# A change to a kernel

A Trainium2 kernel in Tile for eight cores. Each change is traced through the code before it is run; then its result is given, and at the end why.

## The inputs

From the reference program:

~~~python
D_MODEL = 1024
BATCH = 1
SEQ = 512
DEPTH = 1
CHUNK = 64
Q_BLOCK = 128
N_META = 16
SB_HEADS = 8
SB_HEAD_DIM = 64
GLA_HEADS = 4
GLA_HEAD_DK = 128
GLA_HEAD_DV = 256
GATE_RANK = 16
GATE_TAU = 16.0
D_FF = 2816
CONV_W = 3
N_BRANCHES = 2
EPS = 1e-6
SB_WIDTH = SB_HEADS * SB_HEAD_DIM
GLA_K_WIDTH = GLA_HEADS * GLA_HEAD_DK
GLA_V_WIDTH = GLA_HEADS * GLA_HEAD_DV
IN_WIDTHS = (SB_WIDTH, SB_WIDTH, SB_WIDTH, GLA_K_WIDTH, GLA_K_WIDTH, GLA_V_WIDTH, GLA_V_WIDTH, GATE_RANK, N_BRANCHES * D_MODEL)
IN_TOTAL = 3 * SB_WIDTH + 2 * GLA_K_WIDTH + 2 * GLA_V_WIDTH + GATE_RANK + N_BRANCHES * D_MODEL
kernel_name = "hybrid_stickbreak_gla_convffn_block"
_drawn_inputs = setup_float32
def setup_float32(seed: int = 0) -> dict:
    key = jax.random.key(0)
    ks = jax.random.split(key, 20)
    f32 = jnp.float32
    def nrm(k, shape, scale):
        return jax.random.normal(k, shape, f32) * scale
    def gain(k, n):
        return 1.0 + 0.02 * jax.random.normal(k, (DEPTH, n), f32)
    return {
        "x": nrm(ks[0], (BATCH, SEQ, D_MODEL), 1.0),
        "meta_tokens": nrm(ks[1], (N_META, D_MODEL), 1.0),
        "norm_mix_pre": gain(ks[2], D_MODEL),
        "w_in": nrm(ks[3], (DEPTH, D_MODEL, IN_TOTAL), D_MODEL ** -0.5),
        "w_gk_up": nrm(ks[4], (DEPTH, GATE_RANK, GLA_K_WIDTH), GATE_RANK ** -0.5),
        "b_gk": nrm(ks[5], (DEPTH, GLA_K_WIDTH), 0.1),
        "gla_head_norm": gain(ks[6], GLA_HEAD_DV),
        "w_sb_out": nrm(ks[7], (DEPTH, SB_WIDTH, D_MODEL), SB_WIDTH ** -0.5),
        "w_gla_out": nrm(ks[8], (DEPTH, GLA_V_WIDTH, D_MODEL), GLA_V_WIDTH ** -0.5),
        "w_o": nrm(ks[9], (DEPTH, D_MODEL, D_MODEL), D_MODEL ** -0.5),
        "norm_mix_post": gain(ks[10], D_MODEL),
        "norm_ffn_pre": gain(ks[11], D_MODEL),
        "w_ffn_up": nrm(ks[12], (DEPTH, D_MODEL, D_FF), D_MODEL ** -0.5),
        "w_ffn_gate": nrm(ks[13], (DEPTH, D_MODEL, D_FF), D_MODEL ** -0.5),
        "conv_w": nrm(ks[14], (DEPTH, CONV_W, D_FF), CONV_W ** -0.5),
        "conv_b": nrm(ks[15], (DEPTH, D_FF), 0.02),
        "w_ffn_down": nrm(ks[16], (DEPTH, D_FF, D_MODEL), D_FF ** -0.5),
        "norm_ffn_post": gain(ks[17], D_MODEL),
    }
def setup_float32(seed=0):
    import zlib
    import numpy as np
    out = dict(_drawn_inputs(seed))
    spreads = {}
    factors = {'gla_head_norm': 4.892,
     'norm_mix_post': 3.547,
     'norm_ffn_pre': 3.407,
     'conv_b': 4.79,
     'norm_ffn_post': 4.973}
    for name, (base, spread) in spreads.items():
        noise = np.random.default_rng([zlib.crc32(name.encode()), seed]).standard_normal(out[name].shape)
        drawn = base * np.exp(spread * noise) if base else spread * noise
        out[name] = __import__('jax').numpy.asarray(drawn.astype(out[name].dtype))
    for name, factor in factors.items():
        out[name] = (out[name] * factor).astype(out[name].dtype)
    return out
def setup_inputs():
    return {k: jnp.asarray(v).astype(jnp.bfloat16) for k, v in setup_float32(0).items()}
~~~

## The kernel

This version passes the check below. Parts that the changes do not touch are left out, as marked.

~~~python
from concourse import mybir, bass
from concourse.masks import make_identity
F = mybir.ActivationFunctionType
A = mybir.AluOpType
G = [list(range(8))]
ALL = ("core_a", "core_b", "hbm")
def input_shard_spec():
    return {
        "w_gk_up": (None, None, ("core_a", "core_b")),
        "b_gk": (None, ("core_a", "core_b")),
        "gla_head_norm": (None, "hbm"),
        "w_ffn_up": (None, None, ALL),
        "w_ffn_gate": (None, None, ALL),
        "conv_w": (None, None, ALL),
        "conv_b": (None, ALL),
    }
def kernel(tc, ins, outs):
    nc = tc.nc
    bf = mybir.dt.bfloat16
    f32 = mybir.dt.float32
    V, S, P, T = nc.vector, nc.scalar, nc.gpsimd, nc.tensor
    out = outs[0]
    x = ins["x"]
    HALF = [(0, 272), (272, 256)]
    EPS = 1e-6
    with tc.sbuf_pool(name="sb", bufs=1) as pool, tc.psum_pool(name="ps", bufs=1) as psum, nc.allow_low_precision(reason="gates are sent as bf16"), tc.manual_schedule(engines={mybir.EngineType.PE, mybir.EngineType.Activation, mybir.EngineType.DVE}):
        def sb(shape, dt, name, tag=None):
            return pool.tile(shape, dt, name=name, tag=tag or name)
        def ps(tag, n, shape=None, dt=None):
            return psum.tile(shape or [128, 512], dt or f32, name=tag, tag=tag, bufs=n)
        LNEXP = "natural_log_exp_and_others"
# ... lines 32 to 38 left out
        epsc = sb([128, 1], f32, "epsc")
# ... lines 40 to 42 left out
        ident = sb([128, 128], bf, "ident")
        make_identity(nc, ident[:])
        def warm(n, cols=512):
            w = ps("p", 5)
            for _ in range(n):
                T.matmul(w[:, 0:cols], lhsT=ones[:], rhs=onef[:, 0:cols], start=True, stop=True)
# ... lines 49 to 52 left out
        P.affine_select(out=negtri[:], in_=negone[:], pattern=[[-1, 128]], compare_op=A.is_ge, fill=0.0, base=0, channel_multiplier=1)
        smask = sb([128, 128], bf, "smask")
        P.memset(smask[:], 0.0)
        P.affine_select(out=smask[:], in_=smask[:], pattern=[[1, 128]], compare_op=A.is_ge, fill=-1e30, base=-1, channel_multiplier=-1)
        cmask = sb([128, 128], bf, "cmask")
        P.affine_select(out=cmask[:], in_=ones[:], pattern=[[1, 128]], compare_op=A.is_ge, fill=0.0, base=0, channel_multiplier=-1)
        pairm = sb([128, 2, 64], f32, "pairm")
        for a in range(2):
            for b in range(2):
                P.tensor_copy(pairm[64 * a:64 * a + 64, b, :], ident[64 * a:64 * a + 64, 64 * a:64 * a + 64])
        xt = [sb([128, 1024], bf, f"x{j}") for j in range(5)]
        nc.sync.dma_start(out=xt[0][16:128, :], in_=x[0, 0:112, :])
        S.dma_start(out=xt[0][0:16, :], in_=ins["meta_tokens"][:, :])
        S.dma_start(out=xt[4][0:16, :], in_=x[0, 496:512, :])
        for j in range(1, 4):
            nc.sync.dma_start(out=xt[j][:], in_=x[0, 128 * j - 16:128 * j + 112, :])
        gprow = sb([8, 128], bf, "gprow")
        vrow = sb([18, 128], bf, "vrow")
        S.dma_start(out=gprow[:], in_=ins["norm_mix_pre"][0].rearrange("(k p) -> k p", p=128))
        S.dma_start(out=vrow[16:17, :], in_=ins["b_gk"][0:1, :])
        nc.sync.dma_start(out=vrow[17:18, :], in_=ins["gla_head_norm"][0:1, :])
        win = ins["w_in"]
        groups = [("q", 64 * pid, 64), ("k", 512 + 64 * pid, 64), ("glr", 4608, 16), ("v", 1024 + 64 * pid, 64),
                  ("gv", 2560 + 128 * pid, 128), ("gk", 2048 + 128 * hid, 128), ("gq", 1536 + 128 * hid, 128),
# ... lines 77 to 79 left out
        for nm, off, n in groups:
# ... lines 81 to 83 left out
        for nm, off, n in groups:
# ... lines 85 to 90 left out
        for nm, off, n in groups:
# ... lines 92 to 94 left out
                xo = sb([66, 1024], bf, "xo")
# ... lines 96 to 104 left out
        for w, nm in ((wsb, "w_sb_out"), (wgl, "w_gla_out"), (wo, "w_o")):
            for i in range(4 if nm == "w_sb_out" else 8):
                nc.sync.dma_start(out=w[:, i, :], in_=ins[nm][0, 128 * i:128 * i + 128, :])
        wup = sb([128, 8, 352], bf, "wup")
        wga = sb([128, 8, 352], bf, "wga")
        for w, nm in ((wup, "w_ffn_up"), (wga, "w_ffn_gate")):
            for i in range(4):
                nc.sync.dma_start(out=w[:, 2 * i:2 * i + 2, :], in_=ins[nm][0, 256 * i:256 * i + 256, :].rearrange("(k p) c -> p k c", p=128))
        MT = [(0, 128), (128, 128), (256, 96)]
        crow = sb([12, 128], bf, "crow")
        P.memset(crow[:], 0.0)
        for m, (m0, mn) in enumerate(MT):
            nc.sync.dma_start(out=crow[4 * m:4 * m + 3, 0:mn], in_=ins["conv_w"][0, :, m0:m0 + mn])
            nc.sync.dma_start(out=crow[4 * m + 3:4 * m + 4, 0:mn], in_=ins["conv_b"][0:1, m0:m0 + mn])
        cw = sb([128, 3, 4], f32, "cw")
        gfp = sb([128, 512], bf, "gfp")
        for hf in range(2):
            nc.sync.dma_start(out=gfp[64 * hf:64 * hf + 64, :], in_=ins["norm_ffn_post"][0:1, 512 * hf:512 * hf + 512].broadcast_to([64, 512]))
        wd = [[], [], []]
        wsrc = ins["w_ffn_down"][0].rearrange("(r q) c -> q r c", q=352)
        wd2tag = ["x0", "x1", "x2", "x3", "x4", "w_gq", "w_gk", "w_gr"]
        def load_wd(m, rows, first=None):
            m0, mn = MT[m]
            for r in rows:
                t = sb([128, 1024], bf, f"wd{m}_{r}", wd2tag[r] if m == 2 else None)
                wd[m].append(t)
                if first is not None and r == rows[0]:
                    first(t)
                for c in range(2):
                    nc.sync.dma_start(out=t[0:mn, 512 * c:512 * c + 512], in_=wsrc[m0:m0 + mn, r, 512 * c:512 * c + 512])
        load_wd(0, range(8))
        load_wd(1, range(5))
        pvc = ps("z", 3, [128, 512], bf)
        T.transpose(pvc[:, 0:8], gprow[:], ident[0:8, 0:8])
        g_pre = sb([128, 8], f32, "g_pre")
        hnT = sb([128, 8, 528], bf, "hnT")
# ... lines 141 to 144 left out
        COL = {0: 0, 4: 1, 1: 2, 2: 3, 3: 4}
        dgs = {}
        pts = {}
        def kn(j):
            return 128 if j < 4 else 16
        def sqA(j):
            S.activation(junk[:], xt[j][:], F.Square, accum_out=ssq[:, COL[j]:COL[j] + 1])
        def sqV(j):
            n = kn(j)
            V.scalar_tensor_tensor(junk2[0:n, :], xt[j][0:n, :], 1.0, xt[j][0:n, :], A.mult, A.mult, accum_out=ssq[0:n, COL[j]:COL[j] + 1])
        def rstd(a, b):
            S.activation(lg[:, a:b], ssq[:, a:b], F.Ln, scale=1.0 / 1024, bias=epsc[:])
            S.activation(rs[:, a:b], lg[:, a:b], F.Exp, scale=-0.5)
        def diag(j):
            n = kn(j)
            dgs[j] = sb([128, 128], bf, f"dg{j}")
            V.tensor_scalar(dgs[j][0:n, 0:n], ident[0:n, 0:n], rs[0:n, COL[j]:COL[j] + 1], None, A.mult)
        def tr(j):
            n = kn(j)
            pts[j] = []
            for hf in range(2):
                pt = ps("p", 5)
                pts[j].append(pt)
                for k in range(4):
                    T.matmul(pt[:, 128 * k:128 * k + n], lhsT=xt[j][0:n, 128 * (4 * hf + k):128 * (4 * hf + k) + 128], rhs=dgs[j][0:n, 0:n], start=True, stop=True)
        def evac(j, hf, eng):
            n = kn(j)
            pt = pts[j][hf]
            if eng is V:
                V.tensor_tensor(hnT[:, 4 * hf:4 * hf + 4, 128 * j:128 * j + n], pt[:].rearrange("p (k t) -> p k t", k=4)[:, :, 0:n],
                                g_pre[:, 4 * hf:4 * hf + 4].unsqueeze(2).broadcast_to([128, 4, n]), A.mult)
            else:
                for k in range(4):
                    S.activation(hnT[:, 4 * hf + k, 128 * j:128 * j + n], pt[:, 128 * k:128 * k + n], F.Identity, scale=g_pre[:, 4 * hf + k:4 * hf + k + 1])
# ... lines 179 to 181 left out
        V.tensor_copy(g_pre[:], pvc[:, 0:8])
# ... lines 183 to 213 left out
        HALFG = [(14, 258), (272, 256)]
        def proj(nm, hf, m=128, halves=HALF):
            t0, tn = halves[hf]
            pt = ps("p", 5)
            for k in range(8):
                T.matmul(pt[0:m, 0:tn], lhsT=wsl[nm][:, k, 0:m], rhs=hnT[:, k, t0:t0 + tn], start=(k == 0), stop=(k == 7))
            return pt, t0, tn
        qT = sb([64, 528], bf, "qT")
        kT = sb([64, 528], bf, "kT")
        for hf in range(2):
# ... lines 224 to 233 left out
        vcol = sb([128, 18], f32, "vcol")
        pvc = ps("z", 3, [128, 512], bf)
        T.transpose(pvc[:, 0:18], vrow[:], ident[0:18, 0:18])
        V.tensor_copy(vcol[:], pvc[:, 0:18])
        g_post, g_fpre, ghn = vcol[:, 0:8], vcol[:, 8:16], vcol[:, 17:18]
        nbgk = sb([128, 1], f32, "nbgk")
        V.tensor_scalar(nbgk[:], vcol[:, 16:17], -1.0, None, A.mult)
        vt = sb([128, 5, 192], bf, "vt")
        def vproj(js):
            pt = ps("p", 5)
            for u, j in enumerate(js):
                n = kn(j)
                for k in range(8):
                    T.matmul(pt[0:n, 192 * u:192 * u + 192], lhsT=hnT[:, k, 128 * j:128 * j + n], rhs=wsl["v"][:, k, :], start=(k == 0), stop=(k == 7))
            return pt, js
        def vevac(a):
            pt, js = a
            n = kn(js[0])
            V.tensor_copy(vt[0:n, js[0]:js[0] + len(js), :], pt[0:n, 0:192 * len(js)].rearrange("p (u c) -> p u c", u=len(js)))
        v01 = vproj((0, 1))
        sp = sb([128, 528], f32, "sp")
        for t0, tn in HALF:
# ... lines 256 to 260 left out
        ZP = [(0, 0, 512, 0, 0), (1, 128, 400, 1, 0), (0, 512, 16, 1, 400), (2, 256, 272, 2, 0), (3, 384, 144, 2, 272), (4, 512, 16, 2, 416)]
        BW = [512, 416, 416]
        spz = sb([128, 3, 512], bf, "spz")
        wz = sb([128, 3, 512], bf, "wz")
# ... lines 265 to 278 left out
        C = sb([128, 528], f32, "C")
# ... lines 280 to 284 left out
        D = sb([128, 528], f32, "D")
# ... lines 286 to 294 left out
        S.preload_act_table_set(LNEXP)
# ... lines 296 to 303 left out
        for hf in range(2):
            pt, t0, tn = proj("gk", hf)
            V.tensor_tensor(kt[:, t0:t0 + tn], pt[:, 0:tn], ek[:, t0:t0 + tn], A.mult)
        for b in range(3):
# ... lines 308 to 323 left out
        for hf in range(2):
# ... lines 325 to 327 left out
        grs = []
        def srmul(hf):
            pt, t0, tn = grs[hf]
            V.tensor_tensor(sr[:, t0:t0 + tn], sr[:, t0:t0 + tn], pt[:, 0:tn], A.mult)
        def sigm(name, pt, tn, outs_):
            e = sb([128, 272], f32, name)
            S.activation(e[:, 0:tn], pt[:, 0:tn], F.Exp, scale=-1.0)
            S.activation(e[:, 0:tn], e[:, 0:tn], F.Ln, bias=1.0)
            for o_, i_ in outs_(e):
                S.activation(o_, i_, F.Exp, scale=-1.0)
        for hf in range(2):
# ... lines 339 to 346 left out
        sbs = sb([128, 8, 66], bf, "sbs")
        po = [ps("z", 3) for _ in HALF]
        for hi_, (t0, tn) in enumerate(HALF):
# ... lines 350 to 356 left out
        pa = ps("p", 5)
        pa4 = ps("p", 5)
# ... lines 359 to 364 left out
        U = sb([128, 4, 128], f32, "U")
        Tb = sb([128, 4, 128], bf, "Tb")
        V.tensor_copy(U[:, 0, :], pb[:, 0:128])
        att = sb([128, 5, 128], bf, "att")
        srmul(0)
        for c in range(4):
# ... lines 371 to 373 left out
            if c == 2:
                V.tensor_tensor(att[:, 0:4, :], pa[:].rearrange("p (a b) -> p a b", a=4), cmask[:].unsqueeze(1).broadcast_to([128, 4, 128]), A.mult)
                V.tensor_tensor(att[0:16, 4, 0:16], pa4[0:16, 0:16], cmask[0:16, 0:16], A.mult)
        srmul(1)
        xoT = sb([128, 8, 66], bf, "xoT")
        pxo = ps("p", 5, [128, 8, 66], bf)
        for k in range(8):
            T.transpose(pxo[:, k, :], xo[:, 128 * k:128 * k + 128], ident[0:66, 0:66])
        V.tensor_copy(sbs[:, 0:4, 0:64], po[0][:, 16:272].rearrange("p (r t) -> p r t", r=4))
        V.tensor_copy(sbs[:, 4:8, 0:64], po[1][:, 0:256].rearrange("p (r t) -> p r t", r=4))
        V.tensor_copy(sbs[:, :, 64:66], po[0][:, 14:16].unsqueeze(1).broadcast_to([128, 8, 2]))
        grx = sb([128, 8, 132], bf, "grx")
        srx = sb([128, 8, 66], bf, "srx")
        orx = sb([128, 8, 66], bf, "orx")
        qs = sb([16, 8, 66], bf, "qs")
        qrx = sb([16, 8, 66], bf, "qrx")
        c16 = sb([16, 128], bf, "c16")
        P.memset(c16[:], 1.0 / 16)
        PAT = "R P S F -> S P R F"
        gts = sb([128, 8, 132], bf, "gts")
# ... lines 394 to 397 left out
        def gate(gi, nm, hf):
            pt, t0, tn = proj(nm, hf, halves=HALFG)
            def rest():
                g4 = gts[:, 4 * hf:4 * hf + 4, 66 * gi:66 * gi + 64]
                if hf == 0:
                    sigm(f"e{nm}0", pt, tn, lambda e: [(g4, e[:, 2:258].rearrange("p (r t) -> p r t", r=4)), (gts[:, :, 66 * gi + 64:66 * gi + 66], e[:, 0:2].unsqueeze(1).broadcast_to([128, 8, 2]))])
                else:
                    sigm(f"e{nm}1", pt, tn, lambda e: [(g4, e[:, 0:256].rearrange("p (r t) -> p r t", r=4))])
            return rest
        def omm(hf):
            t0, tn = HALF[hf]
            poo = ps("p", 5)
            poos[hf] = poo
            for st in range(2):
                for j in range(st, 5):
                    n = kn(j)
                    lo, hi = max(128 * j, t0), min(128 * j + n, t0 + tn)
                    if lo >= hi:
                        continue
                    if st == 0:
                        T.matmul(poo[:, lo - t0:hi - t0], lhsT=vt[0:n, j, 64:192], rhs=att[0:n, j, lo - 128 * j:hi - 128 * j], start=(lo == t0), stop=False, skip_group_check=True)
                    else:
                        T.matmul(poo[:, lo - t0:hi - t0], lhsT=Tb[:, j - 1, :], rhs=qt[:, lo:hi], start=False, stop=False, skip_group_check=True)
        def osquare(hf):
            t0, tn = HALF[hf]
            x0 = 14 if hf == 0 else 0
            S.activation(osq[:, t0 + x0:t0 + tn], poos[hf][:, x0:tn], F.Square)
        def oscale(hf):
            t0, tn = HALF[hf]
            x0 = 16 if hf == 0 else 0
            V.scalar_tensor_tensor(os_[:, 4 * hf:4 * hf + 4, 0:64], poos[hf][:, x0:x0 + 256].rearrange("p (r t) -> p r t", r=4), ghn, sr[:, t0 + x0:t0 + x0 + 256].rearrange("p (r t) -> p r t", r=4), A.mult, A.mult)
            if hf == 0:
                V.scalar_tensor_tensor(hal[:], poos[hf][:, 14:16], ghn, sr[:, 14:16], A.mult, A.mult)
                V.tensor_copy(os_[:, :, 64:66], hal[:].unsqueeze(1).broadcast_to([128, 8, 2]))
        def ossq(hf):
            t0, tn = HALF[hf]
            x0 = 14 if hf == 0 else 0
            pss = ps("z", 3)
            T.matmul(pss[0:16, x0:tn], lhsT=ones[:, 0:16], rhs=osq[:, t0 + x0:t0 + tn], start=True, stop=True)
            x0 = 16 if hf == 0 else 0
            if hf == 0:
                V.tensor_copy(qs[:, :, 64:66], pss[0:16, 14:16].unsqueeze(1).broadcast_to([16, 8, 2]))
            V.tensor_copy(qs[:, 4 * hf:4 * hf + 4, 0:64], pss[0:16, x0:x0 + 256].rearrange("p (r t) -> p r t", r=4))
        with tc.collective(replica_groups=G, shared_outs=[srx[:], orx[:], grx[:], qrx[:]], sems=4) as cc:
            cc.remote_dma_broadcast_einops(srx[:], sbs[:], remote_sem=cc.sems[0], rearrange=PAT)
            gsA = gate(0, "gs", 0)
            omm(0)
# ... lines 445 to 447 left out
            gsB = gate(0, "gs", 1)
            gsA()
            ossq(0)
            ossq(1)
            cc.remote_dma_broadcast_einops(qrx[:], qs[:], remote_sem=cc.sems[3], rearrange=PAT)
            oscale(0)
            oscale(1)
            cc.remote_dma_broadcast_einops(orx[:], os_[:], remote_sem=cc.sems[1], rearrange=PAT)
            ggA = gate(1, "gg", 0)
            gsB()
            ggB = gate(1, "gg", 1)
            V.tensor_copy(xoT[:], pxo[:])
            ggA()
            cc.wait_inc(cc.sems[0], 16, acquire=[srx[:]])
            cc.wait_inc(cc.sems[3], 16, acquire=[qrx[:]])
            cc.wait_inc(cc.sems[1], 16, acquire=[orx[:]])
            sbx = sb([128, 4, 66], bf, "sbx")
            s2 = srx[:].rearrange("p (h b) t -> p b h t", b=2)
# ... lines 466 to 476 left out
            cc.remote_dma_broadcast_einops(grx[:], gts[:], remote_sem=cc.sems[2], rearrange=PAT)
            cc.wait_inc(cc.sems[2], 16, acquire=[grx[:]])
        mp = sb([128, 8, 66], bf, "mp", "osq")
        psb = [ps("z", 3) for _ in range(2)]
        on = sb([128, 8, 66], bf, "on", "kt")
        V.tensor_tensor(on[:].rearrange("p (h b) t -> p h b t", b=2), orx[:].rearrange("p (h b) t -> p h b t", b=2), rsh[:].unsqueeze(2).broadcast_to([128, 4, 2, 66]), A.mult)
        pgl = [ps("p", 5) for _ in range(2)]
        for hf in range(2):
# ... lines 485 to 488 left out
        pcw = ps("z", 3, [128, 512], bf)
        T.transpose(pcw[:, 0:12], crow[:], ident[0:12, 0:12])
        V.tensor_copy(cw[:].rearrange("p a b -> p (a b)"), pcw[:, 0:12])
        ysb = sb([128, 8, 66], bf, "ysb")
        ygl = sb([128, 8, 66], bf, "ygl")
        for hf in range(2):
            S.activation(ysb[:, 4 * hf:4 * hf + 4, :], psb[hf][:, 0:264].rearrange("p (a b) -> p a b", a=4), F.Copy)
            for m in range(4):
# ... lines 497 to 500 left out
        for hf in range(2):
            sl = slice(4 * hf, 4 * hf + 4)
            V.tensor_tensor(ysb[:, sl, :], ysb[:, sl, :], grx[:, sl, 0:66], A.mult)
            V.tensor_tensor(ygl[:, sl, :], ygl[:, sl, :], grx[:, sl, 66:132], A.mult)
# ... lines 505 to 508 left out
        for kh in range(2):
            for hf in range(2):
# ... lines 511 to 514 left out
                if kh == 1:
                    v4 = pmx[hf][:, 0:264].rearrange("p (a b) -> p a b", a=4)
                    S.activation(msq[:, 4 * hf:4 * hf + 4, :], v4, F.Square)
                    V.tensor_tensor(mg[:, 4 * hf:4 * hf + 4, :], v4, g_post[:, 4 * hf:4 * hf + 4].unsqueeze(2).broadcast_to([128, 4, 66]), A.mult)
        def chan_rstd(sq, eps, nm):
            pr = ps("z", 3)
            for k in range(8):
                T.matmul(pr[:, 0:66], lhsT=ones[:], rhs=sq[:, k, :], start=(k == 0), stop=(k == 7))
            ln = sb([128, 66], f32, "ln" + nm)
            rr = sb([128, 66], bf, "rr" + nm)
            S.activation(ln[:], pr[:, 0:66], F.Ln, scale=1.0 / 1024, bias=eps[:])
            S.activation(rr[:], ln[:], F.Exp, scale=-0.5)
            return rr
        r1 = chan_rstd(msq, epsc, "a")
        warm(6)
        h1 = sb([128, 8, 66], bf, "h1", "qt")
        hg = sb([128, 8, 66], bf, "hg")
        hsq = sb([128, 8, 66], bf, "hsq", "kT")
        for hf in range(2):
# ... lines 534 to 537 left out
        r2 = chan_rstd(hsq, epsc, "b")
        for hf in range(2):
            sl = slice(4 * hf, 4 * hf + 4)
            V.tensor_tensor(hg[:, sl, :], h1[:, sl, :], g_fpre[:, sl].unsqueeze(2).broadcast_to([128, 4, 66]), A.mult)
        hs = [sb([128, 4, 64], bf, f"hs{i}") for i in range(2)]
        hh = sb([128, 8, 2], bf, "hh")
        for hf in range(2):
            sl = slice(4 * hf, 4 * hf + 4)
            V.tensor_tensor(hs[hf][:], hg[:, sl, 0:64], r2[:, 0:64].unsqueeze(1).broadcast_to([128, 4, 64]), A.mult)
        V.tensor_tensor(hh[:], hg[:, :, 64:66], r2[:, 64:66].unsqueeze(1).broadcast_to([128, 8, 2]), A.mult)
        load_wd(1, range(5, 8), lambda t: V.tensor_copy(t[0:1, 0:1], hs[1][0:1, 0, 0:1]))
        load_wd(2, range(8))
        hrx = [sb([128, 8, 4, 64], bf, f"hrx{i}", ["wz", "hrx1"][i]) for i in range(2)]
        with tc.collective(replica_groups=G, shared_outs=[hrx[0][:], hrx[1][:]], sems=2) as cc:
            for hf in range(2):
                cc.remote_dma_broadcast_einops(hrx[hf][:].rearrange("p r k t -> p r (k t)"), hs[hf][:].rearrange("p k t -> p (k t)"), remote_sem=cc.sems[hf], repeat="R p f -> S p R f")
            for hf in range(2):
                cc.wait_inc(cc.sems[hf], 16, acquire=[hrx[hf][:]])
        S.preload_act_table(F.Gelu_apprx_tanh)
        warm(5)
        pht = ps("z", 3, [128, 512], bf)
        for k in range(8):
            hf = k // 4
            T.transpose(pht[64 * hf:64 * hf + 64, 128 * (k % 4):128 * (k % 4) + 128], h1[:, k, 0:64], ident[:])
        h1t = sb([128, 512], bf, "h1t")
        V.tensor_copy(h1t[:], pht[:])
        phal = ps("z", 3)
        for m, (m0, mn) in enumerate(MT):
# ... lines 566 to 568 left out
        arx = [sb([128, 8, 64], bf, f"arx{m}") for m in range(3)]
# ... lines 570 to 572 left out
        for m, (m0, mn) in enumerate(MT):
# ... lines 574 to 577 left out
        def mmF(pt, w, m, ks):
            m0, mn = MT[m]
            for k in ks:
                T.matmul(pt[0:mn, :].rearrange("p (r t) -> p r t", r=8), lhsT=w[:, k, m0:m0 + mn], rhs=hrx[k // 4][:, :, k % 4, :], start=(k == 0), stop=(k == 7), skip_group_check=True)
        def conv(m, pu):
            mn = MT[m][1]
            y = sb([128, 512], f32, "y", ["sp", "C", "D"][m])
            S.activation(y[0:mn, :], pu[0:mn, :], F.Identity, scale=cw[0:mn, m, 2:3], bias=cw[0:mn, m, 3:4])
            V.scalar_tensor_tensor(y[0:mn, 1:512], pu[0:mn, 0:511], cw[0:mn, m, 1:2], y[0:mn, 1:512], A.mult, A.add)
            V.scalar_tensor_tensor(y[0:mn, 2:512], pu[0:mn, 0:510], cw[0:mn, m, 0:1], y[0:mn, 2:512], A.mult, A.add)
            V.tensor_tensor(y[0:mn, 0:2], y[0:mn, 0:2], hc[0:mn, m, :], A.add)
            return y
        def gelu(m, y):
            mn = MT[m][1]
            ges[m] = sb([128, 512], f32, "ge", ["eq", "ek", "sr"][m])
            S.activation(ges[m][0:mn, :], y[0:mn, :], F.Gelu_apprx_tanh)
        with tc.collective(replica_groups=G, shared_outs=[a[:] for a in arx], sems=3) as cc:
            def fin(m):
                mn = MT[m][1]
                V.tensor_tensor(acs[m][0:mn].rearrange("p r t -> p (r t)"), ges[m][0:mn, :], pgs[m][0:mn, :], A.mult)
                cc.remote_dma_broadcast_einops(arx[m][:], acs[m][:], remote_sem=cc.sems[m], rearrange=PAT)
            pus = [ps("p", 5) for _ in range(3)]
            mmF(pus[0], wup, 0, range(4))
            mmF(pus[1], wup, 1, range(4))
# ... lines 602 to 607 left out
            mmF(pus[2], wup, 2, range(8))
# ... lines 609 to 616 left out
            for m in range(3):
                cc.wait_inc(cc.sems[m], 16, acquire=[arx[m][:]])
        pd = ps("z", 3)
        nmm = 0
        for m, (m0, mn) in enumerate(MT):
            for r in range(8):
                for hf in range(2):
                    T.matmul(pd[64 * hf:64 * hf + 64, :], lhsT=arx[m][0:mn, r, :], rhs=wd[m][r][0:mn, 512 * hf:512 * hf + 512], start=(m == 0 and r == 0), stop=(m == 2 and r == 7), skip_group_check=True)
        jk = sb([128, 512], bf, "jk")
        fss = sb([128, 1], f32, "fss")
        S.activation(jk[:], pd[:], F.Square, accum_out=fss[:])
        fg = sb([128, 512], f32, "fg")
        V.tensor_tensor(fg[:], pd[:], gfp[:], A.mult)
        ppr = ps("z", 3)
        T.matmul(ppr[:, 0:1], lhsT=pairm[:].rearrange("p a b -> p (a b)"), rhs=fss[:], start=True, stop=True)
        fl = sb([128, 1], f32, "fl")
        fr = sb([128, 1], f32, "fr")
        S.activation(fl[:], ppr[:, 0:1], F.Ln, scale=1.0 / 1024, bias=epsc[:])
        S.activation(fr[:], fl[:], F.Exp, scale=-0.5)
        fo = [sb([128, 256], bf, f"fo{i}") for i in range(2)]
        frx = [sb([128, 8, 256], bf, f"frx{i}", ["hnT", "y4"][i]) for i in range(2)]
        with tc.collective(replica_groups=G, shared_outs=[a[:] for a in frx], sems=2) as cc:
            for i in range(2):
                sl = slice(256 * i, 256 * i + 256)
                V.scalar_tensor_tensor(fo[i][:], fg[:, sl], fr[:], h1t[:, sl], A.mult, A.add)
                cc.remote_dma_broadcast_einops(frx[i][:], fo[i][:], remote_sem=cc.sems[i], repeat="R p f -> S p R f")
            for i in range(2):
                cc.wait_inc(cc.sems[i], 16, acquire=[frx[i][:]])
                for hf in range(2):
                    q = nc.sync if hf == 0 else S
                    q.dma_start(out=out[0, :, 512 * hf + 256 * i:512 * hf + 256 * i + 256].rearrange("(r t) c -> t r c", r=8), in_=frx[i][64 * hf:64 * hf + 64, :, :])
~~~

## The check

Each version is built for the chip and then run in the instruction-level simulator with its race detector on. The run must end, and the outputs must be finite and agree with the reference within bounds. A version can fail by a data race, a semaphore race, a deadlock, NaN or inf, wrong values, a read of memory that it has not written, or a refusal by the build. The simulator fills memory that was never written with NaN and refuses most reads of bytes that still belong to an earlier tile. Tile gives a tile its slot at its first write; tiles of one tag take their slots in the order in which the code first writes them, while other ready work may be reordered; a deadlock over slots is found when the kernel is built.

## Change 1, to the kernel above

~~~diff
--- before.py
+++ after.py
@@ -23,7 +23,7 @@
     x = ins["x"]
     HALF = [(0, 272), (272, 256)]
     EPS = 1e-6
-    with tc.sbuf_pool(name="sb", bufs=1) as pool, tc.psum_pool(name="ps", bufs=1) as psum, nc.allow_low_precision(reason="gates are sent as bf16"), tc.manual_schedule(engines={mybir.EngineType.PE, mybir.EngineType.Activation, mybir.EngineType.DVE}):
+    with tc.sbuf_pool(name="sb", bufs=1) as pool, tc.psum_pool(name="ps", bufs=1) as psum, nc.allow_low_precision(reason="gates are sent as bf16"), tc.manual_schedule(engines={mybir.EngineType.PE, mybir.EngineType.Activation, mybir.EngineType.DVE, mybir.EngineType.SP}):
         def sb(shape, dt, name, tag=None):
             return pool.tile(shape, dt, name=name, tag=tag or name)
         def ps(tag, n, shape=None, dt=None):
@@ -56,21 +56,21 @@
         P.affine_select(out=smask[:], in_=smask[:], pattern=[[1, 128]], compare_op=A.is_ge, fill=-1e30, base=-1, channel_multiplier=-1)
         cmask = sb([128, 128], bf, "cmask")
         P.affine_select(out=cmask[:], in_=ones[:], pattern=[[1, 128]], compare_op=A.is_ge, fill=0.0, base=0, channel_multiplier=-1)
-        pairm = sb([128, 2, 64], f32, "pairm")
-        for a in range(2):
-            for b in range(2):
-                P.tensor_copy(pairm[64 * a:64 * a + 64, b, :], ident[64 * a:64 * a + 64, 64 * a:64 * a + 64])
+        quad = sb([128, 4, 32], f32, "quad")
+        for a in range(4):
+            for b in range(4):
+                P.tensor_copy(quad[32 * a:32 * a + 32, b, :], ident[32 * a:32 * a + 32, 32 * a:32 * a + 32])
         xt = [sb([128, 1024], bf, f"x{j}") for j in range(5)]
         nc.sync.dma_start(out=xt[0][16:128, :], in_=x[0, 0:112, :])
         S.dma_start(out=xt[0][0:16, :], in_=ins["meta_tokens"][:, :])
         S.dma_start(out=xt[4][0:16, :], in_=x[0, 496:512, :])
         for j in range(1, 4):
             nc.sync.dma_start(out=xt[j][:], in_=x[0, 128 * j - 16:128 * j + 112, :])
-        gprow = sb([8, 128], bf, "gprow")
-        vrow = sb([18, 128], bf, "vrow")
-        S.dma_start(out=gprow[:], in_=ins["norm_mix_pre"][0].rearrange("(k p) -> k p", p=128))
-        S.dma_start(out=vrow[16:17, :], in_=ins["b_gk"][0:1, :])
-        nc.sync.dma_start(out=vrow[17:18, :], in_=ins["gla_head_norm"][0:1, :])
+        gprow = sb([10, 128], bf, "gprow")
+        vrow = sb([16, 128], bf, "vrow")
+        S.dma_start(out=gprow[0:8, :], in_=ins["norm_mix_pre"][0].rearrange("(k p) -> k p", p=128))
+        S.dma_start(out=gprow[8:9, :], in_=ins["b_gk"][0:1, :])
+        S.dma_start(out=gprow[9:10, :], in_=ins["gla_head_norm"][0:1, :])
         win = ins["w_in"]
         groups = [("q", 64 * pid, 64), ("k", 512 + 64 * pid, 64), ("glr", 4608, 16), ("v", 1024 + 64 * pid, 64),
                   ("gv", 2560 + 128 * pid, 128), ("gk", 2048 + 128 * hid, 128), ("gq", 1536 + 128 * hid, 128),
@@ -117,9 +117,9 @@
             nc.sync.dma_start(out=crow[4 * m:4 * m + 3, 0:mn], in_=ins["conv_w"][0, :, m0:m0 + mn])
             nc.sync.dma_start(out=crow[4 * m + 3:4 * m + 4, 0:mn], in_=ins["conv_b"][0:1, m0:m0 + mn])
         cw = sb([128, 3, 4], f32, "cw")
-        gfp = sb([128, 512], bf, "gfp")
-        for hf in range(2):
-            nc.sync.dma_start(out=gfp[64 * hf:64 * hf + 64, :], in_=ins["norm_ffn_post"][0:1, 512 * hf:512 * hf + 512].broadcast_to([64, 512]))
+        gfp = sb([128, 256], bf, "gfp")
+        for q in range(4):
+            nc.sync.dma_start(out=gfp[32 * q:32 * q + 32, :], in_=ins["norm_ffn_post"][0:1, 256 * q:256 * q + 256].broadcast_to([32, 256]))
         wd = [[], [], []]
         wsrc = ins["w_ffn_down"][0].rearrange("(r q) c -> q r c", q=352)
         wd2tag = ["x0", "x1", "x2", "x3", "x4", "w_gq", "w_gk", "w_gr"]
@@ -135,8 +135,8 @@
         load_wd(0, range(8))
         load_wd(1, range(5))
         pvc = ps("z", 3, [128, 512], bf)
-        T.transpose(pvc[:, 0:8], gprow[:], ident[0:8, 0:8])
-        g_pre = sb([128, 8], f32, "g_pre")
+        T.transpose(pvc[:, 0:10], gprow[:], ident[0:10, 0:10])
+        g_pre = sb([128, 10], f32, "g_pre")
         hnT = sb([128, 8, 528], bf, "hnT")
         lg = sb([128, 5], f32, "lg")
         rs = sb([128, 5], f32, "rs")
@@ -179,7 +179,7 @@
         sqV(4)
         sqA(0)
         rstd(0, 1)
-        V.tensor_copy(g_pre[:], pvc[:, 0:8])
+        V.tensor_copy(g_pre[:], pvc[:, 0:10])
         diag(0)
         tr(0)
         warm(2)
@@ -212,10 +212,12 @@
         evac(3, 0, S)
         evac(3, 1, V)
         HALFG = [(14, 258), (272, 256)]
-        def proj(nm, hf, m=128, halves=HALF):
+        def proj(nm, hf, m=128, halves=HALF, between=None):
             t0, tn = halves[hf]
             pt = ps("p", 5)
             for k in range(8):
+                if k == 5 and between is not None:
+                    between()
                 T.matmul(pt[0:m, 0:tn], lhsT=wsl[nm][:, k, 0:m], rhs=hnT[:, k, t0:t0 + tn], start=(k == 0), stop=(k == 7))
             return pt, t0, tn
         qT = sb([64, 528], bf, "qT")
@@ -231,13 +233,9 @@
                 T.matmul(pgr[32 * i:32 * i + 16, 0:132], lhsT=wsl["glr"][:, k, 0:16], rhs=hnT[:, k, 132 * i:132 * i + 132], start=(k == 0), stop=(k == 7), tile_position=(0, 32 * i))
         for i in range(4):
             V.tensor_copy(glr[:, 132 * i:132 * i + 132], pgr[32 * i:32 * i + 16, 0:132])
-        vcol = sb([128, 18], f32, "vcol")
-        pvc = ps("z", 3, [128, 512], bf)
-        T.transpose(pvc[:, 0:18], vrow[:], ident[0:18, 0:18])
-        V.tensor_copy(vcol[:], pvc[:, 0:18])
-        g_post, g_fpre, ghn = vcol[:, 0:8], vcol[:, 8:16], vcol[:, 17:18]
+        ghn = g_pre[:, 9:10]
         nbgk = sb([128, 1], f32, "nbgk")
-        V.tensor_scalar(nbgk[:], vcol[:, 16:17], -1.0, None, A.mult)
+        V.tensor_scalar(nbgk[:], g_pre[:, 8:9], -1.0, None, A.mult)
         vt = sb([128, 5, 192], bf, "vt")
         def vproj(js):
             pt = ps("p", 5)
@@ -292,6 +290,14 @@
         v4 = vproj((4,))
         vevac(v23)
         vevac(v4)
+        xoT = sb([128, 8, 66], bf, "xoT")
+        pxo = ps("p", 5, [128, 8, 66], bf)
+        for k in range(8):
+            T.transpose(pxo[:, k, :], xo[:, 128 * k:128 * k + 128], ident[0:66, 0:66])
+        vcol = sb([128, 16], f32, "vcol")
+        pvc = ps("p", 5, [128, 512], bf)
+        T.transpose(pvc[:, 0:16], vrow[:], ident[0:16, 0:16])
+        g_post, g_fpre = vcol[:, 0:8], vcol[:, 8:16]
         S.preload_act_table_set(LNEXP)
         eq = sb([128, 528], f32, "eq")
         ek = sb([128, 528], f32, "ek")
@@ -304,6 +310,9 @@
         for hf in range(2):
             pt, t0, tn = proj("gk", hf)
             V.tensor_tensor(kt[:, t0:t0 + tn], pt[:, 0:tn], ek[:, t0:t0 + tn], A.mult)
+            if hf == 0:
+                V.tensor_copy(vcol[:], pvc[:, 0:16])
+                V.tensor_copy(xoT[:], pxo[:])
         for b in range(3):
             for (j, q0, n, bb, o) in ZP:
                 if bb != b:
@@ -355,7 +364,7 @@
                 for cg in range(2):
                     T.matmul(po[hi_][64 * cg:64 * cg + 64, lo - t0:hi - t0], lhsT=vt[0:kk, j, 0:64], rhs=wz[0:kk, b, o + lo - q0:o + hi - q0], start=(lo == t0 and j == 0), stop=False, skip_group_check=True)
         pa = ps("p", 5)
-        pa4 = ps("p", 5)
+        pa4 = ps("z", 3)
         for j in range(5):
             n = kn(j)
             T.matmul((pa[0:n, 128 * j:128 * j + n] if j < 4 else pa4[0:n, 0:n]), lhsT=kt[:, 128 * j:128 * j + n], rhs=qt[:, 128 * j:128 * j + n], start=True, stop=True, skip_group_check=True)
@@ -364,25 +373,18 @@
             T.matmul(pb[:, 128 * c:128 * c + 128], lhsT=ktok[:, c, :], rhs=vt[:, c, 64:192], start=True, stop=True, skip_group_check=True)
         U = sb([128, 4, 128], f32, "U")
         Tb = sb([128, 4, 128], bf, "Tb")
+        att = sb([128, 5, 128], bf, "att")
+        V.tensor_tensor(att[:, 0:4, :], pa[:].rearrange("p (a b) -> p a b", a=4), cmask[:].unsqueeze(1).broadcast_to([128, 4, 128]), A.mult)
+        V.tensor_tensor(att[0:16, 4, 0:16], pa4[0:16, 0:16], cmask[0:16, 0:16], A.mult)
         V.tensor_copy(U[:, 0, :], pb[:, 0:128])
-        att = sb([128, 5, 128], bf, "att")
-        srmul(0)
         for c in range(4):
             if c > 0:
                 V.scalar_tensor_tensor(U[:, c, :], U[:, c - 1, :], en[:, c - 1:c], pb[:, 128 * c:128 * c + 128], A.mult, A.add)
             S.activation(Tb[:, c, :], U[:, c, :], F.Identity, scale=en[:, c:c + 1])
-            if c == 2:
-                V.tensor_tensor(att[:, 0:4, :], pa[:].rearrange("p (a b) -> p a b", a=4), cmask[:].unsqueeze(1).broadcast_to([128, 4, 128]), A.mult)
-                V.tensor_tensor(att[0:16, 4, 0:16], pa4[0:16, 0:16], cmask[0:16, 0:16], A.mult)
+        srmul(0)
         srmul(1)
-        xoT = sb([128, 8, 66], bf, "xoT")
-        pxo = ps("p", 5, [128, 8, 66], bf)
-        for k in range(8):
-            T.transpose(pxo[:, k, :], xo[:, 128 * k:128 * k + 128], ident[0:66, 0:66])
-        V.tensor_copy(sbs[:, 0:4, 0:64], po[0][:, 16:272].rearrange("p (r t) -> p r t", r=4))
-        V.tensor_copy(sbs[:, 4:8, 0:64], po[1][:, 0:256].rearrange("p (r t) -> p r t", r=4))
-        V.tensor_copy(sbs[:, :, 64:66], po[0][:, 14:16].unsqueeze(1).broadcast_to([128, 8, 2]))
-        grx = sb([128, 8, 132], bf, "grx")
+        grx = sb([128, 8, 66], bf, "grx")
+        g2rx = sb([128, 8, 66], bf, "g2rx")
         srx = sb([128, 8, 66], bf, "srx")
         orx = sb([128, 8, 66], bf, "orx")
         qs = sb([16, 8, 66], bf, "qs")
@@ -390,17 +392,19 @@
         c16 = sb([16, 128], bf, "c16")
         P.memset(c16[:], 1.0 / 16)
         PAT = "R P S F -> S P R F"
-        gts = sb([128, 8, 132], bf, "gts")
+        gts = sb([128, 8, 66], bf, "gts")
+        gts2 = sb([128, 8, 66], bf, "gts2")
         os_ = sb([128, 8, 66], bf, "os")
         osq = sb([128, 528], bf, "osq")
         hal = sb([128, 2], f32, "hal")
         poos = [None, None]
-        def gate(gi, nm, hf):
-            pt, t0, tn = proj(nm, hf, halves=HALFG)
+        def gate(gi, nm, hf, between=None):
+            pt, t0, tn = proj(nm, hf, halves=HALFG, between=between)
+            dst = (gts, gts2)[gi]
             def rest():
-                g4 = gts[:, 4 * hf:4 * hf + 4, 66 * gi:66 * gi + 64]
+                g4 = dst[:, 4 * hf:4 * hf + 4, 0:64]
                 if hf == 0:
-                    sigm(f"e{nm}0", pt, tn, lambda e: [(g4, e[:, 2:258].rearrange("p (r t) -> p r t", r=4)), (gts[:, :, 66 * gi + 64:66 * gi + 66], e[:, 0:2].unsqueeze(1).broadcast_to([128, 8, 2]))])
+                    sigm(f"e{nm}0", pt, tn, lambda e: [(g4, e[:, 2:258].rearrange("p (r t) -> p r t", r=4)), (dst[:, :, 64:66], e[:, 0:2].unsqueeze(1).broadcast_to([128, 8, 2]))])
                 else:
                     sigm(f"e{nm}1", pt, tn, lambda e: [(g4, e[:, 0:256].rearrange("p (r t) -> p r t", r=4))])
             return rest
@@ -438,29 +442,34 @@
             if hf == 0:
                 V.tensor_copy(qs[:, :, 64:66], pss[0:16, 14:16].unsqueeze(1).broadcast_to([16, 8, 2]))
             V.tensor_copy(qs[:, 4 * hf:4 * hf + 4, 0:64], pss[0:16, x0:x0 + 256].rearrange("p (r t) -> p r t", r=4))
-        with tc.collective(replica_groups=G, shared_outs=[srx[:], orx[:], grx[:], qrx[:]], sems=4) as cc:
-            cc.remote_dma_broadcast_einops(srx[:], sbs[:], remote_sem=cc.sems[0], rearrange=PAT)
+        with tc.collective(replica_groups=G, shared_outs=[srx[:], orx[:], grx[:], qrx[:], g2rx[:]], sems=5) as cc:
             gsA = gate(0, "gs", 0)
+            gsB = gate(0, "gs", 1)
             omm(0)
             omm(1)
             osquare(0)
             osquare(1)
-            gsB = gate(0, "gs", 1)
             gsA()
-            ossq(0)
-            ossq(1)
+            V.tensor_copy(sbs[:, 0:4, 0:64], po[0][:, 16:272].rearrange("p (r t) -> p r t", r=4))
+            V.tensor_copy(sbs[:, 4:8, 0:64], po[1][:, 0:256].rearrange("p (r t) -> p r t", r=4))
+            V.tensor_copy(sbs[:, :, 64:66], po[0][:, 14:16].unsqueeze(1).broadcast_to([128, 8, 2]))
+            cc.remote_dma_broadcast_einops(srx[:], sbs[:], remote_sem=cc.sems[0], rearrange=PAT)
+            oscale(0)
+            def between():
+                ossq(0)
+                ossq(1)
+            ggA = gate(1, "gg", 0, between)
+            oscale(1)
             cc.remote_dma_broadcast_einops(qrx[:], qs[:], remote_sem=cc.sems[3], rearrange=PAT)
-            oscale(0)
-            oscale(1)
             cc.remote_dma_broadcast_einops(orx[:], os_[:], remote_sem=cc.sems[1], rearrange=PAT)
-            ggA = gate(1, "gg", 0)
             gsB()
-            ggB = gate(1, "gg", 1)
-            V.tensor_copy(xoT[:], pxo[:])
-            ggA()
+            cc.remote_dma_broadcast_einops(grx[:], gts[:], remote_sem=cc.sems[2], rearrange=PAT)
             cc.wait_inc(cc.sems[0], 16, acquire=[srx[:]])
             cc.wait_inc(cc.sems[3], 16, acquire=[qrx[:]])
             cc.wait_inc(cc.sems[1], 16, acquire=[orx[:]])
+            cc.wait_inc(cc.sems[2], 16, acquire=[grx[:]])
+            ggB = gate(1, "gg", 1)
+            ggA()
             sbx = sb([128, 4, 66], bf, "sbx")
             s2 = srx[:].rearrange("p (h b) t -> p b h t", b=2)
             V.tensor_copy(sbx[0:64], s2[0:64, 0])
@@ -474,8 +483,8 @@
             S.activation(lnh[:], phs[:, 0:264], F.Ln, scale=1.0 / 256, bias=epsc[:])
             S.activation(rsh[:].rearrange("p a b -> p (a b)"), lnh[:], F.Exp, scale=-0.5)
             ggB()
-            cc.remote_dma_broadcast_einops(grx[:], gts[:], remote_sem=cc.sems[2], rearrange=PAT)
-            cc.wait_inc(cc.sems[2], 16, acquire=[grx[:]])
+            cc.remote_dma_broadcast_einops(g2rx[:], gts2[:], remote_sem=cc.sems[4], rearrange=PAT)
+            cc.wait_inc(cc.sems[4], 16, acquire=[g2rx[:]])
         mp = sb([128, 8, 66], bf, "mp", "osq")
         psb = [ps("z", 3) for _ in range(2)]
         on = sb([128, 8, 66], bf, "on", "kt")
@@ -486,13 +495,11 @@
                 mb = 4 * hf + m
                 for k in range(4):
                     T.matmul(psb[hf][:, 66 * m:66 * m + 66], lhsT=wsb[:, k, 128 * mb:128 * mb + 128], rhs=sbx[:, k, :], start=(k == 0), stop=(k == 3), skip_group_check=True)
-        pcw = ps("z", 3, [128, 512], bf)
-        T.transpose(pcw[:, 0:12], crow[:], ident[0:12, 0:12])
-        V.tensor_copy(cw[:].rearrange("p a b -> p (a b)"), pcw[:, 0:12])
         ysb = sb([128, 8, 66], bf, "ysb")
         ygl = sb([128, 8, 66], bf, "ygl")
         for hf in range(2):
             S.activation(ysb[:, 4 * hf:4 * hf + 4, :], psb[hf][:, 0:264].rearrange("p (a b) -> p a b", a=4), F.Copy)
+            V.tensor_tensor(ysb[:, 4 * hf:4 * hf + 4, :], ysb[:, 4 * hf:4 * hf + 4, :], grx[:, 4 * hf:4 * hf + 4, :], A.mult)
             for m in range(4):
                 mb = 4 * hf + m
                 for k in range(8):
@@ -500,8 +507,7 @@
             S.activation(ygl[:, 4 * hf:4 * hf + 4, :], pgl[hf][:, 0:264].rearrange("p (a b) -> p a b", a=4), F.Copy)
         for hf in range(2):
             sl = slice(4 * hf, 4 * hf + 4)
-            V.tensor_tensor(ysb[:, sl, :], ysb[:, sl, :], grx[:, sl, 0:66], A.mult)
-            V.tensor_tensor(ygl[:, sl, :], ygl[:, sl, :], grx[:, sl, 66:132], A.mult)
+            V.tensor_tensor(ygl[:, sl, :], ygl[:, sl, :], g2rx[:, sl, :], A.mult)
             V.tensor_tensor(mp[:, sl, :], ysb[:, sl, :], ygl[:, sl, :], A.add)
         pmx = [ps("p", 5) for _ in range(2)]
         msq = sb([128, 8, 66], bf, "msq", "qT")
@@ -539,28 +545,33 @@
         for hf in range(2):
             sl = slice(4 * hf, 4 * hf + 4)
             V.tensor_tensor(hg[:, sl, :], h1[:, sl, :], g_fpre[:, sl].unsqueeze(2).broadcast_to([128, 4, 66]), A.mult)
-        hs = [sb([128, 4, 64], bf, f"hs{i}") for i in range(2)]
+        hs = [sb([128, 2, 64], bf, f"hs{i}") for i in range(4)]
         hh = sb([128, 8, 2], bf, "hh")
-        for hf in range(2):
-            sl = slice(4 * hf, 4 * hf + 4)
-            V.tensor_tensor(hs[hf][:], hg[:, sl, 0:64], r2[:, 0:64].unsqueeze(1).broadcast_to([128, 4, 64]), A.mult)
+        for i in range(4):
+            V.tensor_tensor(hs[i][:], hg[:, 2 * i:2 * i + 2, 0:64], r2[:, 0:64].unsqueeze(1).broadcast_to([128, 2, 64]), A.mult)
         V.tensor_tensor(hh[:], hg[:, :, 64:66], r2[:, 64:66].unsqueeze(1).broadcast_to([128, 8, 2]), A.mult)
-        load_wd(1, range(5, 8), lambda t: V.tensor_copy(t[0:1, 0:1], hs[1][0:1, 0, 0:1]))
+        load_wd(1, range(5, 8), lambda t: V.tensor_copy(t[0:1, 0:1], hs[3][0:1, 0, 0:1]))
         load_wd(2, range(8))
-        hrx = [sb([128, 8, 4, 64], bf, f"hrx{i}", ["wz", "hrx1"][i]) for i in range(2)]
-        with tc.collective(replica_groups=G, shared_outs=[hrx[0][:], hrx[1][:]], sems=2) as cc:
-            for hf in range(2):
-                cc.remote_dma_broadcast_einops(hrx[hf][:].rearrange("p r k t -> p r (k t)"), hs[hf][:].rearrange("p k t -> p (k t)"), remote_sem=cc.sems[hf], repeat="R p f -> S p R f")
-            for hf in range(2):
-                cc.wait_inc(cc.sems[hf], 16, acquire=[hrx[hf][:]])
+        hrx = [sb([128, 8, 2, 64], bf, f"hrx{i}") for i in range(4)]
+        with tc.collective(replica_groups=G, shared_outs=[a[:] for a in hrx], sems=4) as cc:
+            for i in range(4):
+                cc.remote_dma_broadcast_einops(hrx[i][:].rearrange("p r k t -> p r (k t)"), hs[i][:].rearrange("p k t -> p (k t)"), remote_sem=cc.sems[i], repeat="R p f -> S p R f")
+            for i in range(4):
+                cc.wait_inc(cc.sems[i], 16, acquire=[hrx[i][:]])
         S.preload_act_table(F.Gelu_apprx_tanh)
         warm(5)
-        pht = ps("z", 3, [128, 512], bf)
-        for k in range(8):
-            hf = k // 4
-            T.transpose(pht[64 * hf:64 * hf + 64, 128 * (k % 4):128 * (k % 4) + 128], h1[:, k, 0:64], ident[:])
-        h1t = sb([128, 512], bf, "h1t")
-        V.tensor_copy(h1t[:], pht[:])
+        h1t = []
+        for g in range(2):
+            pht = ps("z", 3, [128, 256], bf)
+            for k in range(8):
+                q = k // 2
+                T.transpose(pht[32 * q:32 * q + 32, 128 * (k % 2):128 * (k % 2) + 128], h1[:, k, 32 * g:32 * g + 32], ident[:], tile_position=(0, 32 * q))
+            h1t.append((sb([128, 256], bf, f"h1t{g}"), pht))
+        for t, pht in h1t:
+            V.tensor_copy(t[:], pht[:])
+        pcw = ps("z", 3, [128, 512], bf)
+        T.transpose(pcw[:, 0:12], crow[:], ident[0:12, 0:12])
+        V.tensor_copy(cw[:].rearrange("p a b -> p (a b)"), pcw[:, 0:12])
         phal = ps("z", 3)
         for m, (m0, mn) in enumerate(MT):
             for k in range(8):
@@ -578,7 +589,7 @@
         def mmF(pt, w, m, ks):
             m0, mn = MT[m]
             for k in ks:
-                T.matmul(pt[0:mn, :].rearrange("p (r t) -> p r t", r=8), lhsT=w[:, k, m0:m0 + mn], rhs=hrx[k // 4][:, :, k % 4, :], start=(k == 0), stop=(k == 7), skip_group_check=True)
+                T.matmul(pt[0:mn, :].rearrange("p (r t) -> p r t", r=8), lhsT=w[:, k, m0:m0 + mn], rhs=hrx[k // 2][:, :, k % 2, :], start=(k == 0), stop=(k == 7), skip_group_check=True)
         def conv(m, pu):
             mn = MT[m][1]
             y = sb([128, 512], f32, "y", ["sp", "C", "D"][m])
@@ -597,15 +608,17 @@
                 V.tensor_tensor(acs[m][0:mn].rearrange("p r t -> p (r t)"), ges[m][0:mn, :], pgs[m][0:mn, :], A.mult)
                 cc.remote_dma_broadcast_einops(arx[m][:], acs[m][:], remote_sem=cc.sems[m], rearrange=PAT)
             pus = [ps("p", 5) for _ in range(3)]
-            mmF(pus[0], wup, 0, range(4))
-            mmF(pus[1], wup, 1, range(4))
+            for m in range(3):
+                mmF(pus[m], wup, m, range(2))
+            mmF(pus[0], wup, 0, range(2, 4))
+            mmF(pus[1], wup, 1, range(2, 4))
             mmF(pus[0], wup, 0, range(4, 8))
             y0 = conv(0, pus[0])
             gelu(0, y0)
             mmF(pus[1], wup, 1, range(4, 8))
             y1 = conv(1, pus[1])
             gelu(1, y1)
-            mmF(pus[2], wup, 2, range(8))
+            mmF(pus[2], wup, 2, range(2, 8))
             for m in range(3):
                 pgs[m] = ps("p", 5)
                 mmF(pgs[m], wga, m, range(8))
@@ -616,32 +629,47 @@
             S.preload_act_table_set(LNEXP)
             for m in range(3):
                 cc.wait_inc(cc.sems[m], 16, acquire=[arx[m][:]])
-        pd = ps("z", 3)
-        nmm = 0
-        for m, (m0, mn) in enumerate(MT):
+        pd = [ps("z", 3) for _ in range(2)]
+        def down(g, m):
+            mn = MT[m][1]
             for r in range(8):
-                for hf in range(2):
-                    T.matmul(pd[64 * hf:64 * hf + 64, :], lhsT=arx[m][0:mn, r, :], rhs=wd[m][r][0:mn, 512 * hf:512 * hf + 512], start=(m == 0 and r == 0), stop=(m == 2 and r == 7), skip_group_check=True)
-        jk = sb([128, 512], bf, "jk")
-        fss = sb([128, 1], f32, "fss")
-        S.activation(jk[:], pd[:], F.Square, accum_out=fss[:])
-        fg = sb([128, 512], f32, "fg")
-        V.tensor_tensor(fg[:], pd[:], gfp[:], A.mult)
-        ppr = ps("z", 3)
-        T.matmul(ppr[:, 0:1], lhsT=pairm[:].rearrange("p a b -> p (a b)"), rhs=fss[:], start=True, stop=True)
-        fl = sb([128, 1], f32, "fl")
-        fr = sb([128, 1], f32, "fr")
-        S.activation(fl[:], ppr[:, 0:1], F.Ln, scale=1.0 / 1024, bias=epsc[:])
-        S.activation(fr[:], fl[:], F.Exp, scale=-0.5)
-        fo = [sb([128, 256], bf, f"fo{i}") for i in range(2)]
-        frx = [sb([128, 8, 256], bf, f"frx{i}", ["hnT", "y4"][i]) for i in range(2)]
+                for q in range(4):
+                    T.matmul(pd[g][32 * q:32 * q + 32, 0:256], lhsT=arx[m][0:mn, r, 32 * g:32 * g + 32], rhs=wd[m][r][0:mn, 256 * q:256 * q + 256], start=(m == 0 and r == 0), stop=(m == 2 and r == 7), skip_group_check=True, tile_position=(0, 32 * q))
+        fss = [sb([128, 1], f32, f"fss{g}") for g in range(2)]
+        fg = [sb([128, 256], f32, f"fg{g}") for g in range(2)]
+        fo = [sb([128, 256], bf, f"fo{g}") for g in range(2)]
+        frx = [sb([128, 8, 256], bf, f"frx{g}", ["hnT", "frx1"][g]) for g in range(2)]
+        def stats(g):
+            jk = sb([128, 256], bf, f"jk{g}")
+            S.activation(jk[:], pd[g][:, 0:256], F.Square, accum_out=fss[g][:])
+            V.tensor_tensor(fg[g][:], pd[g][:, 0:256], gfp[:], A.mult)
+        def norm(g):
+            ppr = ps("p", 5)
+            T.matmul(ppr[:, 0:1], lhsT=quad[:].rearrange("p a b -> p (a b)"), rhs=fss[g][:], start=True, stop=True)
+            fl = sb([128, 1], f32, f"fl{g}")
+            fr = sb([128, 1], f32, f"fr{g}")
+            S.activation(fl[:], ppr[:, 0:1], F.Ln, scale=1.0 / 1024, bias=epsc[:])
+            S.activation(fr[:], fl[:], F.Exp, scale=-0.5)
+            V.scalar_tensor_tensor(fo[g][:], fg[g][:], fr[:], h1t[g][0][:], A.mult, A.add)
         with tc.collective(replica_groups=G, shared_outs=[a[:] for a in frx], sems=2) as cc:
-            for i in range(2):
-                sl = slice(256 * i, 256 * i + 256)
-                V.scalar_tensor_tensor(fo[i][:], fg[:, sl], fr[:], h1t[:, sl], A.mult, A.add)
-                cc.remote_dma_broadcast_einops(frx[i][:], fo[i][:], remote_sem=cc.sems[i], repeat="R p f -> S p R f")
-            for i in range(2):
-                cc.wait_inc(cc.sems[i], 16, acquire=[frx[i][:]])
-                for hf in range(2):
-                    q = nc.sync if hf == 0 else S
-                    q.dma_start(out=out[0, :, 512 * hf + 256 * i:512 * hf + 256 * i + 256].rearrange("(r t) c -> t r c", r=8), in_=frx[i][64 * hf:64 * hf + 64, :, :])
+            def send(g):
+                cc.remote_dma_broadcast_einops(frx[g][:], fo[g][:], remote_sem=cc.sems[g], repeat="R p f -> S p R f")
+            def store(g, q, eng):
+                eng.dma_start(out=out[0, :, 256 * q:256 * q + 256].rearrange("(r g t) c -> g t r c", r=8, g=2)[g], in_=frx[g][32 * q:32 * q + 32, :, :])
+            for m in range(3):
+                down(0, m)
+            stats(0)
+            down(1, 0)
+            norm(0)
+            send(0)
+            down(1, 1)
+            down(1, 2)
+            stats(1)
+            norm(1)
+            send(1)
+            cc.wait_inc(cc.sems[0], 16, acquire=[frx[0][:]])
+            for q in range(4):
+                store(0, q, nc.sync)
+            cc.wait_inc(cc.sems[1], 16, acquire=[frx[1][:]])
+            for q in range(4):
+                store(1, q, nc.sync if q % 2 == 0 else S)
~~~

### Trace

1. The diff, in order.
 - `manual_schedule` gains SP, so the sync queue follows written order.
 - `pairm` [128,2,64] becomes `quad` [128,4,32].
 - `gprow` grows to 10 rows (b_gk row 8, gla_head_norm row 9); `vrow` shrinks to 16; `g_pre` is [128,10]; `ghn` and `nbgk` read `g_pre`.
 - `gfp` becomes [128,256] in four 32-partition bands.
 - `proj` and `gate` take `between`.
 - `xoT`/`pxo` moves up and `vcol`/`pvc` moves down, `pvc` into tag "p"; their copies come after the first gk half.
 - `pa4` moves from "p" to "z"; `att` is computed before `U`; both `srmul` follow the loop.
 - `grx` and `gts` split into two tiles each; five semaphores; the `sbs` copies and send move later.
 - `pcw` moves after `pht`.
 - `hs`/`hrx` become four pieces with four semaphores, and `hrx0` leaves tag "wz".
 - `h1t`, `pd`, `fss`, `fg`, `fo`, `frx` are split by token half g, with column tiles of 32.

2. SP order. Could an in-order sync queue block on something that comes later? `load_wd(1, range(5, 8), ...)` waits for the V copy from `hs[3]`; `hs[3]` is written just above it. `load_wd(2, ...)` reuses x0..x4, w_gq, w_gk and w_gr, whose readers (`tr`, the squares, the projections) are all written earlier. The stores at the end follow `cc.wait_inc`. No SP entry is printed ahead of what it needs. Lines 81 to 104 hold other loads and are not shown.

3. `gprow`. Rows 0:8, 8:9 and 9:10 are three DMAs covering all ten rows. b_gk per core is 512/4 = 128 and gla_head_norm 256/2 = 128, so each row is full. `T.transpose(pvc[:, 0:10], gprow[:], ident[0:10, 0:10])` contracts over 10 partitions, and `V.tensor_copy(g_pre[:], pvc[:, 0:10])` precedes every use. Column 8 goes to `nbgk`, column 9 to `ghn`. `evac` indexes only 0:8.

4. `vrow`. Rows 0:16 must hold norm_mix_post and norm_ffn_pre. The old code took `vcol[:, 0:8]` and `[:, 8:16]` from them, and only rows 16 and 17 had printed loads, so the rest are loaded in left-out lines that the diff does not touch. The transpose over 16 rows reads just those.

5. "p" slots at the early transposes. `v01`, `v23` and `v4` are released by the `vevac` calls written before `pxo`. `pxo` and `pvc` then hold two of five until `if hf == 0:` in the gk loop. If the left-out lines 296 to 303 project gq in two halves and V consumes them there, the worst moment is pxo, pvc, gq0, gq1, gk0: five. The second gk half needs a sixth, and V frees slots before it. `kt` for half 0 precedes the `vcol` copy on V and needs only gk0. No cycle appears in the printed lines; any other "p" tile held across lines 286 to 303 is not visible.

6. `pa4` in "z". `po` holds two of three; `pa4` takes the third. Does `pb` then starve? Its declaration is left out. If it is "z", its first matmul waits for `att[0:16, 4, 0:16]` on V, and the diff puts both `att` operations before `V.tensor_copy(U[:, 0, :], pb[:, 0:128])`. V therefore waits only on pa and pa4, which PE wrote first. If it is "p", the holders are grs0, grs1, pa and pb, four. With the old order a "z" `pb` would have cycled; with the new one it does not.

7. Gate section. "p" order is gsA, gsB, poo0, poo1, ggA: five. Earlier holders (grs, pa) are read by V before the collective. `ggB` is the sixth; gsA's bank is released by the first Exp in `gsA()`, written before. "z": `pss` for both halves needs slots; `po` is read by the three `sbs` copies, which V reaches after `srmul(1)` without needing ossq. PE inside ggA does k = 0..4, both ossq matmuls, then k = 5..7. Does the interleaved `start=True` disturb ggA? The Trainium skill's PSUM page limits that clear to the written bank and quadrants, and `pss` lies in another bank.

8. V order in that section: sbs copies, oscale(0), qs copies, oscale(1). oscale reads `sr` after `srmul`, and `poos` after omm. `os_` halo and halves are complete before the orx send. `qs` columns 64:66 and both halves are complete before the qrx send.

9. Gates. `gts` is filled by gsA (ranks 0:4 and the halo for all eight) and gsB (ranks 4:8) before its send; `gts2` likewise by `ggA()` and `ggB()`. Semaphores 0 to 4 each carry one broadcast and one wait of 16, so no wait can be met by another transfer's increment. `grx` is waited for before `ysb` is multiplied by it, `g2rx` before `ygl`. Each wait needs only sends written above it, so cores cannot wait in a ring here.

10. `pcw`. After `pht` 0 and 1, `pcw` is the third "z" tile, and `phal` reuses one after the V copies. `cw` is written before `conv`. The `hc` lines are left out but sit after `phal`, so also later.

11. `hs` and `hrx`. Piece i carries k = 2i and 2i+1. `mmF` reads `hrx[k // 2][:, :, k % 2, :]`; k = 0 gives piece 0 slot 0, k = 5 piece 2 slot 1, k = 7 piece 3 slot 1. pus[0] and pus[1] run 0:2, 2:4, 4:8; pus[2] runs 0:2, 2:8. Each k occurs once, first with start, last with stop. Space: "wz" falls from 4096 to 3072 bytes and hrx takes 8192 rather than 4096 on its own, a net growth of 3 KiB per partition. "frx1" replaces "y4" at 4 KiB. The full total cannot be formed, but the growth is small.

12. Transposes of `h1`. in_ [128,32], output [32,128] at partition 32q, `tile_position=(0, 32 * q)`; output partition and column tile agree, as the Trainium skill's TensorE page requires. Two k per quadrant fill 256 columns: quadrant q holds channels 256q to 256q+255, matching `gfp` and the wd slice.

13. `pd`. In `down`, lhsT is [mn,32], rhs [mn,256], output quadrant q. Start at m = 0, r = 0 happens once per quadrant of each bank; clearing is per quadrant, so four starts in one bank do not erase each other. g = 0 ends before `stats(0)`; g = 1 accumulates in its own "z" bank while S and V read the first. `ppr` moves to "p", whose pgs holders are consumed by `fin`.

14. Norm. quad[32a+i, b, j] is 1 where i = j, so output m sums fss over the four partitions equal to m mod 32: the four channel bands of one token. That is 1024 channels, agreeing with `scale=1.0 / 1024`. The operand is [128,128] fp32 against fp32 `fss`.

15. Output. `"(r g t) c -> g t r c"` with r=8, g=2 gives t = 32; index g yields [32,8,256], equal to `frx[g][32 * q:32 * q + 32, :, :]`. Eight stores cover 512 tokens by 1024 channels once. frx0 reuses "hnT", whose last reader, ggB's projection, is long done.

16. Weighing: no printed line yields a fault. The riskiest new access is `pb`'s slot, if it stands behind `pa4` in "z"; that is closed by moving the `att` operations above the `U` copy. Next is the hold of pxo and pvc, closed by the copies after the first gk half, with some unseen lines between. The forecast is a pass.

Verdict before the run: it passes the check (chance of passing: 79 in 100).

### Result

The version passed the check.

## Why change 1 passed

A near version read memory that it had not written, or went out of bounds:

~~~text
concourse.bass_interp.WorkerFailure: Worker process crashed during simulation: 2 (exit code 1), 7 (exit code 1)
Worker 2 raised RuntimeError: Attempt to read data for sbuf tensor sbs_658 (id: 88) accessed memory that's uninitialized
(The other workers' errors are in this exception's `raised`, and on stderr.)
~~~

From that version to this one:

~~~diff
--- before.py
+++ after.py
@@ -444,5 +444,4 @@
             V.tensor_copy(qs[:, 4 * hf:4 * hf + 4, 0:64], pss[0:16, x0:x0 + 256].rearrange("p (r t) -> p r t", r=4))
         with tc.collective(replica_groups=G, shared_outs=[srx[:], orx[:], grx[:], qrx[:], g2rx[:]], sems=5) as cc:
-            cc.remote_dma_broadcast_einops(srx[:], sbs[:], remote_sem=cc.sems[0], rearrange=PAT)
             gsA = gate(0, "gs", 0)
             gsB = gate(0, "gs", 1)
@@ -452,4 +451,8 @@
             osquare(1)
             gsA()
+            V.tensor_copy(sbs[:, 0:4, 0:64], po[0][:, 16:272].rearrange("p (r t) -> p r t", r=4))
+            V.tensor_copy(sbs[:, 4:8, 0:64], po[1][:, 0:256].rearrange("p (r t) -> p r t", r=4))
+            V.tensor_copy(sbs[:, :, 64:66], po[0][:, 14:16].unsqueeze(1).broadcast_to([128, 8, 2]))
+            cc.remote_dma_broadcast_einops(srx[:], sbs[:], remote_sem=cc.sems[0], rearrange=PAT)
             oscale(0)
             def between():
@@ -467,7 +470,4 @@
             cc.wait_inc(cc.sems[2], 16, acquire=[grx[:]])
             ggB = gate(1, "gg", 1)
-            V.tensor_copy(sbs[:, 0:4, 0:64], po[0][:, 16:272].rearrange("p (r t) -> p r t", r=4))
-            V.tensor_copy(sbs[:, 4:8, 0:64], po[1][:, 0:256].rearrange("p (r t) -> p r t", r=4))
-            V.tensor_copy(sbs[:, :, 64:66], po[0][:, 14:16].unsqueeze(1).broadcast_to([128, 8, 2]))
             ggA()
             sbx = sb([128, 4, 66], bf, "sbx")
~~~

The easiest place to break was the `srx` broadcast. The change moves the three `V.tensor_copy(sbs[...` lines from above the collective into it, and moves the send, which was the collective's first line, further down; what counts is their relative order. In the passing version all three copies are written directly above `cc.remote_dma_broadcast_einops(srx[:], sbs[:], remote_sem=cc.sems[0], rearrange=PAT)`. Together they cover columns 0:64 of blocks 0:4 and 4:8 and columns 64:66 of all eight, so every byte sent has been written, and the dependency makes the send wait for V.

The near version has the send as the first line in the collective and the copies after `ggB = gate(1, "gg", 1)`. A dependency is taken from earlier accesses in written order, so that send had no writer to wait for; its message says so: `sbs_658` "accessed memory that's uninitialized". The rule is the message's, a read of unwritten SBUF; the ordering follows from Tile's tracking of accesses.

The other sends keep the same shape: `qs`, `os_`, `gts`, `gts2`, `hs`, `acs` and `fo` are each filled above their send. `cc.wait_inc` here holds no engine by itself; later accesses of the acquired buffers wait, and `ggB`, written after the four waits, touches none of those buffers, so it is not stalled by them.

On a chip. No chip run of this version is shown, and a pass in the simulator leaves that open.

The trace in hindsight. The forecast was right. Step 8 came nearest to the cause: it puts the `sbs` copies first in V's order and the `orx` and `qrx` sends after their complete sources, but it does not say that `sbs` is written above its own send. Step 16 ranked `pb`'s slot riskiest instead. Step 7 holds: `ggB` is the sixth "p" tile, and `sigm`'s first Exp, which reads gsA's bank, is written before it. Steps 4, 5 and 6 rested on left-out lines (the norm rows of `vrow`, lines 296 to 303, `pb`'s tag); the pass settles those doubts for the build and simulator.

To carry over. When a change moves a remote broadcast or the copies that fill its source, check that every byte of the source is written above the send in program order, since a writer placed below it gives the send nothing to wait for.
